# A change to a kernel

A Trainium2 kernel in Tile for eight cores. Each change is traced through the code before it is run; then its result is given, and at the end why.

## The inputs

From the reference program:

~~~python
D_MODEL = 1024
BATCH = 1
SEQ = 1024
DEPTH = 1
MEM_LEN = 256
HEAD_DIM = 64
N_ATTN_HEADS = 8
ROT_DIM = HEAD_DIM // 4
ROPE_THETA = 500000.0
DILATED_PATTERNS = ((128, 1), (512, 4), (2048, 16))
N_RET_HEADS = 4
RET_QK_DIM = 64
RET_V_DIM = 128
RET_CHUNK = 128
RET_THETA = 10000.0
N_MEM_HEADS = 4
MEM_HEAD_DIM = D_MODEL // N_MEM_HEADS
D_FF = 2816
EPS = 1e-6
NEG_INF = -1e30
ATTN_WIDTH = N_ATTN_HEADS * HEAD_DIM
RET_QK_WIDTH = N_RET_HEADS * RET_QK_DIM
RET_WIDTH = N_RET_HEADS * RET_V_DIM
MIX_WIDTH = ATTN_WIDTH + RET_WIDTH
IN_SPLITS = (ATTN_WIDTH, ATTN_WIDTH, ATTN_WIDTH, RET_QK_WIDTH, RET_QK_WIDTH, RET_WIDTH, RET_WIDTH)
IN_COLS = sum(IN_SPLITS)
kernel_name = "hymba_dilated_retention_macaron"
_drawn_inputs = setup_float32
def setup_float32(seed: int = 0) -> dict:
    key = jax.random.key(0)
    ks = jax.random.split(key, 20)
    def w(k, shape, fan_in):
        return jax.random.normal(k, shape, jnp.float32) * (fan_in ** -0.5)
    def gain(k, shape):
        return 1.0 + 0.01 * jax.random.normal(k, shape, jnp.float32)
    L = DEPTH
    return {
        "x": jax.random.normal(ks[0], (BATCH, SEQ, D_MODEL), jnp.float32),
        "mem": jax.random.normal(ks[1], (BATCH, MEM_LEN, D_MODEL), jnp.float32),
        "norm_ffn1": gain(ks[2], (L, D_MODEL)),
        "w_ffn1_in": w(ks[3], (L, D_MODEL, 2 * D_FF), D_MODEL),
        "w_ffn1_out": w(ks[4], (L, D_FF, D_MODEL), D_FF),
        "norm_mix": gain(ks[5], (L, D_MODEL)),
        "w_in": w(ks[6], (L, D_MODEL, IN_COLS), D_MODEL),
        "w_out": w(ks[7], (L, MIX_WIDTH, D_MODEL), MIX_WIDTH),
        "norm_cross": gain(ks[8], (L, D_MODEL)),
        "norm_mem": gain(ks[9], (L, D_MODEL)),
        "w_cq": w(ks[10], (L, D_MODEL, D_MODEL), D_MODEL),
        "w_ckv": w(ks[11], (L, D_MODEL, 2 * D_MODEL), D_MODEL),
        "w_co": w(ks[12], (L, D_MODEL, D_MODEL), D_MODEL),
        "norm_ffn2": gain(ks[13], (L, D_MODEL)),
        "w_ffn2_in": w(ks[14], (L, D_MODEL, 2 * D_FF), D_MODEL),
        "w_ffn2_out": w(ks[15], (L, D_FF, D_MODEL), D_FF),
        "norm_final": gain(ks[16], (D_MODEL,)),
    }
def setup_float32(seed=0):
    import zlib
    import numpy as np
    out = dict(_drawn_inputs(seed))
    spreads = {}
    factors = {'norm_ffn1': 8.0,
     'norm_mix': 6.647,
     'norm_cross': 8.0,
     'norm_mem': 8.0,
     'norm_ffn2': 8.0,
     'norm_final': 5.72}
    for name, (base, spread) in spreads.items():
        noise = np.random.default_rng([zlib.crc32(name.encode()), seed]).standard_normal(out[name].shape)
        drawn = base * np.exp(spread * noise) if base else spread * noise
        out[name] = __import__('jax').numpy.asarray(drawn.astype(out[name].dtype))
    for name, factor in factors.items():
        out[name] = (out[name] * factor).astype(out[name].dtype)
    return out
def setup_inputs():
    return {k: jnp.asarray(v).astype(jnp.bfloat16) for k, v in setup_float32(0).items()}
~~~

## The kernel

This version passes the check below. Parts that the changes do not touch are left out, as marked.

~~~python
import math
import ml_dtypes
import numpy as np
import concourse.bass as bass
from concourse import mybir
ACT = mybir.ActivationFunctionType
OP = mybir.AluOpType
AX = mybir.AxisListType
BF = mybir.dt.bfloat16
F16 = mybir.dt.float16
F32 = mybir.dt.float32
I32 = mybir.dt.int32
ALL = [list(range(8))]
S = 1024
D = 1024
FF = 352
EPS = 1e-6
MASKED = -60000.0
def input_shard_spec():
    return {"w_ffn1_out": (None, ("core_a", "core_b", "hbm"), None),
            "w_ffn2_out": (None, ("core_a", "core_b", "hbm"), None)}
def _tables():
# ... lines 23 to 44 left out
    for base, inv in ((0, ia), (64, ir)):
# ... lines 46 to 54 left out
    for c in range(8):
        lg = math.log1p(-(2.0 ** (-5.0 - c // 2)))
        diff = i[None, :] - i[:, None]
        dec[c, :, 0:128] = np.where(diff >= 0, np.exp(lg * np.maximum(diff, 0)), 0.0) * 0.125
        dec[c, :, 128:256] = 0.125 * np.exp(lg * (i + 1.0))[None, :]
        dec[c, :, 256] = np.exp(lg * (127 - i))
        dec[c, :, 257] = np.exp(lg * 128)
    t["dec"] = dec.astype(np.float32)
    return t
SLACK = [0.0, 0.0, 0.1, 0.2, 0.3, 0.3, 0.3, 0.3, 0.4, 0.4]
class Flow:
    LAT = {"P": 0.2, "A": 0.2, "V": 0.15, "G": 0.1}
    def __init__(self):
        self.clk = {"P": 0.0, "A": 0.0, "V": 0.0, "G": 0.0, "D": 0.0}
        self.wr, self.rd, self.eng, self.alive = {}, {}, {}, {}
        self.tasks = []
    def wrap(self, obj, e):
        flow = self
# ... lines 73 to 75 left out
                def call(*args, **kw):
                    r = fn(*args, **kw)
                    flow.note(e, op, args, kw)
                    return r
# ... lines 80 to 95 left out
    def note(self, e, op, args, kw):
# ... lines 97 to 109 left out
        self.end(e, self.begin(e, outs, ins) + cost, outs, ins)
    def sent(self, dst, src, us):
        t = self.begin("G", [], [src])
        self.clk["G"] = t + 0.05
        self.clk["D"] = max(self.clk["D"], t + 0.5) + us
        self.rd[src] = self.clk["D"] + 0.3
        return self.clk["D"] + 0.4
    def received(self, dst, at):
        self.clk["G"] = max(self.clk["G"], at)
        self.wr[dst], self.eng[dst] = self.clk["G"], "G"
    def ready(self, waits):
# ... lines 121 to 127 left out
        return t
    def add(self, gen, rank, after=(), at=0.0):
        t = {"gen": gen, "rank": rank, "after": list(after), "waits": [at], "done": None}
        self.tasks.append(t)
        return t
    def run(self):
        live = list(self.tasks)
        while live:
            cand = []
            now = self.clk["P"]
            for t in live:
                if all(a["done"] is not None for a in t["after"]):
                    r = max([self.ready(t["waits"])] + [a["done"] for a in t["after"]])
                    cand.append((r, t["rank"], t))
            c = min(cand, key=lambda c: max(c[0], now) + SLACK[c[1]])
            t = c[2]
            waits = next(t["gen"], None)
            if waits is None:
                t["done"] = self.ready(t["waits"])
                live.remove(t)
            else:
                t["waits"] = [w if not isinstance(w, float) else self.clk["P"] + w
                              for w in (waits if isinstance(waits, tuple) else (waits,))]
def kernel(tc, ins, outs):
    nc = tc.nc
    G = nc.gpsimd
# ... lines 154 to 156 left out
    flow = Flow()
    T, A, V = flow.wrap(nc.tensor, "P"), flow.wrap(nc.scalar, "A"), flow.wrap(nc.vector, "V")
    with tc.sbuf_pool(name="sb", bufs=1) as sb, tc.psum_pool(name="ps", bufs=1) as ps:
        def tile(shape, dt, name, tag=None, bufs=None):
            kw = {}
            if bufs:
                kw["bufs"] = bufs
            return sb.tile(shape, dt, name=name, tag=tag or name, **kw)
        banks = {"c": [], "f": []}
        def free(tag):
            nb = 5 if tag == "c" else 3
            if len(banks[tag]) < nb:
                return 0.0
            old = banks[tag][-nb][:].name
            return max(0.0, max(flow.rd.get(old, 0.0), flow.wr.get(old, 0.0)) + 0.1 - flow.clk["P"])
        def bank(dt=F32, n=512, tag="c"):
            nb = 5 if tag == "c" else 3
            t = ps.tile([128, n], dt, name=f"bank{tag}{len(banks[tag])}", tag=tag, bufs=nb)
            if len(banks[tag]) >= nb:
                old = banks[tag][-nb][:].name
                flow.rd[t[:].name] = max(flow.rd.get(old, 0.0), flow.wr.get(old, 0.0)) + 0.1
            banks[tag].append(t)
            return t
        H = [tile([128, 8, 512], F16, f"H{h}") for h in range(2)]
        RP = [tile([128, 8, 512], F16, f"RP{h}") for h in range(2)]
        OR = [tile([128, 8, 64], F16, f"OR{h}") for h in range(2)]
        KV = tile([128, 8, 512], F16, "KV")
        with tc.collective(replica_groups=ALL, sems=35,
                           shared_outs=[t[:] for t in (*H, *RP, *OR, KV)]) as cc:
            sems = list(cc.sems)
            def send(dst, src, **pat):
                s = sems.pop(0)
                inc = cc.remote_dma_broadcast_einops(dst, src, remote_sem=s, **pat)
                at = flow.sent(dst.name, src.name, src.free_size() * (1 if "rearrange" in pat else 8) * 0.000712)
                return s, inc, dst, cc.last_trigger, at
            def recv(x):
                cc.wait_inc(x[0], x[1], acquire=[x[2]])
                flow.received(x[2].name, x[4])
            def gather(dst, src):
                return send(dst, src, repeat="R p f -> S p R f")
            def scatter(dst, src):
                return send(dst, src, rearrange="R p S f -> S p R f")
            loads = []
            gate = [None]
            def load(dst, src, window=2):
                ins_ = nc.sync.dma_start(out=dst, in_=src)
                if len(loads) >= window and window:
                    tc.add_manual_dep(ins_.ins, loads[-window].ins.name, mybir.DependencyInfo(
                        mybir.DependencyClass.Sync, mybir.DependencyReason.DATA), reason="pace")
                if gate[0] is not None:
                    tc.add_manual_dep(ins_.ins, gate[0].ins.name, mybir.DependencyInfo(
                        mybir.DependencyClass.Sync, mybir.DependencyReason.DATA), reason="gate")
                    gate[0] = None
                loads.append(ins_)
                return ins_
            ones = tile([128, 128], BF, "ones")
            G.memset(ones[:], 1.0)
            x0 = tile([128, 1024], BF, "x0", tag="w2k0", bufs=4)
# ... lines 215 to 219 left out
            nrow = tile([48, 128], BF, "nrow")
            def ffn_weights(which, between=None):
                w = tile([128, 16 * FF + 3072], BF, f"wf{which}", tag="wf")
                wi = w[:, 0:16 * FF].rearrange("p (k g n) -> p k g n", k=8, g=2)
# ... lines 224 to 232 left out
                def rest():
                    load(wo[:, 0:2], so[0:256].rearrange("(j p) n -> p j n", p=128))
                    load(wo[0:96, 2], so[256:352])
# ... lines 236 to 244 left out
            eye16 = tile([128, 128], F16, "eye16")
            xT = [tile([128, 8, 64], F32, f"xT{h}") for h in range(2)]
            nw = tile([128, 48], F32, "nw")
            def newton(v, shape, name):
                y = tile(shape, F32, "ny_" + name, tag=f"ny{shape[1]}", bufs=2)
                a = tile(shape, F32, "na_" + name, tag=f"na{shape[1]}", bufs=2)
                V.tensor_scalar(y[:].bitcast(I32), v.bitcast(I32), -0.5, 1597463007.0, OP.mult, OP.add)
                V.tensor_tensor(a[:], y[:], y[:], OP.mult)
                V.tensor_tensor(a[:], a[:], v, OP.mult)
                V.scalar_tensor_tensor(a[:], a[:], -10.0 / 3.0, a[:], OP.add, OP.mult)
                V.scalar_tensor_tensor(y[:], a[:], 5.0, y[:], OP.add, OP.mult)
                return y
            def wcol(i, n):
                return nw[:, 8 * i:8 * i + 8].unsqueeze(2).to_broadcast([128, 8, n])
            def norm(h, i, name, src=None):
                sq = tile([128, 8, 64], BF, f"sq{name}", tag=f"w1k{h}", bufs=7)
                A.activation(sq[:], xT[h][:] if src is None else src, ACT.Square)
                if src is not None:
                    V.tensor_copy(xT[h][:], src)
                xw = tile([128, 8, 64], F32, f"xw{name}", tag=f"w2k{h}", bufs=4)
                V.tensor_tensor(xw[:], xT[h][:], wcol(i, 64), OP.mult)
                yield sq
                p = bank(n=64)
                for k in range(8):
                    T.matmul(p[:], ones[:], sq[:, k], start=k == 0, stop=k == 7)
                v = tile([128, 64], F32, f"v{name}", tag="v64", bufs=2)
                V.tensor_scalar(v[:], p[:], 1.0 / D, EPS, OP.mult, OP.add)
                r = newton(v[:], [128, 64], name)
                hN = tile([128, 8, 64], F16, f"hn{name}", tag=f"hn{h}")
                V.tensor_tensor(hN[:], xw[:], r[:].unsqueeze(1).to_broadcast([128, 8, 64]), OP.mult)
                return hN
            def flat(t):
                return t[:].rearrange("p k t -> p (k t)")
            ag = [None, None]
            def spread(h, hN):
                hv = H[h][:].rearrange("p r (a f) -> p a r f", a=2)
                return [gather(hv[:, a], hN[:, 4 * a:4 * a + 4].rearrange("p k t -> p (k t)")) for a in range(2)]
            def start():
                px = bank(BF, 1024)
                for k in range(8):
                    T.transpose(px[:, k * 128:(k + 1) * 128], x0[:, k * 128:(k + 1) * 128], eyeb[:])
                pn = bank(BF, 48)
                T.transpose(pn[:], nrow[:], eyeb[0:48, 0:48])
                V.tensor_scalar(nw[:], pn[:], 0.375, None, OP.mult)
                pv = px[:].rearrange("p (k t) -> p k t", k=8)
                for h in range(2):
                    hN = yield from norm(h, 0, f"x{h}", pv[:, :, h * 64:(h + 1) * 64])
                    ag[h] = spread(h, hN)
                    yield 0.0
            flow.add(start(), 0)
            flow.run()
            flow.tasks.clear()
            gate[0] = ag[0][1][3]
            w1[2]()
            load(eye16[:], tb["eye16"][:, :])
            m0 = [tile([128, 1024], BF, f"m{i}", tag="w2k0", bufs=4) for i in range(2)]
            for i in range(2):
                load(m0[i][:], ins["mem"][0, i * 128:(i + 1) * 128, :])
            wkv = [tile([128, 8, 128], BF, f"wkv{g}", tag=("Kall", "VG")[g]) for g in range(2)]
            ck = ins["w_ckv"][0].rearrange("(k p) n -> p k n", p=128)
            for g in range(2):
                load(wkv[g][:], ck[:, :, bass.ds(pid * 128 + g * 1024, 128)])
            rot = tile([128, 128], F16, "rot")
            load(rot[:], tb["rot"][:, :])
            wm = tile([128, 8, 512], BF, "wm")
            wir = ins["w_in"][0].rearrange("(k p) n -> p k n", p=128)
            pair = pid // 2
            cos = tile([128, 1024], F16, "cos")
            sin = tile([128, 1024], F16, "sin")
            mask = tile([128, 1024], F16, "mask")
# ... lines 315 to 334 left out
            QA = [tile([128, 512], F16, f"QA{h}") for h in range(2)]
            RQ = [tile([128, 512], F16, f"RQ{h}") for h in range(2)]
            RQD = [tile([128, 512], F16, f"RQD{h}") for h in range(2)]
# ... lines 338 to 341 left out
            kv = {}
            def memory():
                mT = []
                for i in range(2):
                    junk = tile([128, 1024], BF, f"junk{i}", tag="w2k1", bufs=4)
                    ss = tile([128, 1], F32, f"ss{i}")
                    A.activation(junk[:], m0[i][:], ACT.Square, accum_out=ss[:])
                    V.tensor_scalar(ss[:], ss[:], 1.0 / D, EPS, OP.mult, OP.add)
                    r = newton(ss[:], [128, 1], f"mem{i}")
                    mn = tile([128, 1024], F16, f"mn{i}", tag="w2k1", bufs=4)
                    V.tensor_scalar(mn[:], m0[i][:], r[:], None, OP.mult)
                    yield mn
                    pm = bank(F16, 1024)
                    for k in range(8):
                        T.transpose(pm[:, k * 128:(k + 1) * 128], mn[:, k * 128:(k + 1) * 128], eye16[:])
                    mt = tile([128, 8, 128], F16, f"mT{i}", tag="w2k1", bufs=4)
                    V.tensor_tensor(mt[:], pm[:].rearrange("p (k t) -> p k t", k=8), wcol(3, 128), OP.mult)
                    mT.append(mt)
                    yield 0.0
                yield mT[1]
                kvs = tile([128, 512], F16, "kvs")
                p = bank()
                for i in range(2):
                    for k in range(8):
                        T.matmul(p[:, i * 128:(i + 1) * 128], wkv[0][:, k], mT[i][:, k], start=k == 0, stop=k == 7)
                    for k in range(8):
                        T.matmul(p[:, 256 + i * 128:384 + i * 128], mT[i][:, k], wkv[1][:, k],
                                 start=k == 0, stop=k == 7)
                A.copy(kvs[:], p[:])
                kv["s"] = kvs
            def keys():
                s = gather(KV[:], kv["s"][:])
                yield s[4] - flow.clk["P"]
                recv(s)
            def ffn(h, w, name):
                wi, wo, _ = w
                recv(ag[h][0])
                acts = []
                for j in range(3):
                    n = 128 if j < 2 else 96
                    for g in range(2):
                        p = bank(tag="f")
                        if g == 0:
                            pg = p
                        for k in range(8):
                            if j == g == 0 and k == 4:
                                recv(ag[h][1])
                            T.matmul(p[0:n], wi[:, k, g, j * 128:j * 128 + n],
                                     H[h][:, :, k * 64:(k + 1) * 64], start=k == 0, stop=k == 7)
                            if k in (1, 3, 5):
                                yield 0.0
                        if g == 0:
                            th = tile([128, 512], F16, f"th{name}{j}", tag="th", bufs=2)
                            A.activation(th[0:n], pg[0:n], ACT.Tanh, scale=0.5)
                            a = tile([128, 512], F16, f"act{name}{j}", tag=f"act{j}")
                            V.scalar_tensor_tensor(a[0:n], th[0:n], 1.0, pg[0:n], OP.add, OP.mult)
                        else:
                            V.tensor_tensor(a[0:n], a[0:n], p[0:n], OP.mult)
                        yield free("f")
                    acts.append(a)
                part = [tile([128, 8, 2, 64], F16, f"part{name}{a}", tag=f"part{a}") for a in range(4)]
                rp = RP[h][:].rearrange("p r f -> p (r f)").rearrange("p (a r f) -> p a r f", a=4, r=8)
                for m in range(8):
                    p = bank(tag="f")
                    for j in range(3):
                        n = 128 if j < 2 else 96
                        T.matmul(p[:], wo[0:n, j, m * 128:(m + 1) * 128], acts[j][0:n], start=j == 0, stop=j == 2)
                    dst = part[m // 2][:, :, m % 2, :]
                    src = p[:].rearrange("p (s t) -> p s t", s=8)
                    if m % 4 == 3:
                        V.tensor_copy(dst, src)
                    else:
                        A.copy(dst, src)
                    if m % 2:
                        a = m // 2
                        got[h].append(scatter(rp[:, a], part[a][:].rearrange("p s m t -> p s (m t)")))
                    yield free("f")
            got = [[], []]
            def total(h, name):
                rp = RP[h][:].rearrange("p r f -> p (r f)").rearrange("p (a r f) -> p a r f", a=4, r=8)
                todo, got[h] = got[h], []
                for a in range(4):
                    yield max(0.0, todo[a][4] - max(flow.clk["P"], 0.0))
                    recv(todo[a])
                    p = bank(n=128)
                    for r in range(8):
                        T.matmul(p[:], eye16[:], rp[:, a, r], start=r == 0, stop=r == 7)
                    xa = xT[h][:, 2 * a:2 * a + 2, :].rearrange("p k t -> p (k t)")
                    V.scalar_tensor_tensor(xa, p[:], 0.25, xa, OP.mult, OP.add)
            def proj(psum, hN, lhsT, at=0, n=8):
                for c in range(n):
                    for k in range(8):
                        T.matmul(psum[:, (at + c) * 64:(at + c + 1) * 64], lhsT(k, c), hN[:, k],
                                 start=k == 0, stop=k == 7)
            state = tile([128, 128], F32, "state")
            RV = [tile([128, 4, 128], F16, f"RV{h}", tag="RV") for h in range(2)]
            rgs = [tile([128, 512], F16, f"rg{h}", tag="rg") for h in range(2)]
            oT = [tile([128, 512], F16, f"oT{h}") for h in range(2)]
            def lead(h):
                hN = yield from norm(h, 1, f"mix{h}")
                kv[h] = spread(h, hN)
            def front(h):
                yield max(0.0, kv[h][0][4] - flow.clk["P"])
                recv(kv[h][0])
                tok = slice(h * 512, h * 512 + 512)
                def part(m):
                    p = bank()
                    for k in range(8):
                        if m == 0 and k == 4:
                            recv(kv[h][1])
                        T.matmul(p[:], wm[:, k, m * 128:(m + 1) * 128], H[h][:, :, k * 64:(k + 1) * 64],
                                 start=k == 0, stop=k == 7)
                    return p
                def raw(p, name):
                    r = tile([128, 512], F16, f"raw{name}{h}", tag=f"w1k{h}", bufs=7)
                    A.copy(r[:], p[:])
                    t1 = tile([128, 512], F16, f"t1{name}{h}", tag=f"w1k{h}", bufs=7)
                    V.tensor_tensor(t1[:], p[:], cos[:, tok], OP.mult)
                    return r, t1
                def turn(r, name):
                    p = bank()
                    T.matmul(p[:], rot[:], r[:], start=True, stop=True)
                    t2 = tile([128, 512], F16, f"t2{name}{h}", tag=f"w1k{h}", bufs=7)
                    V.tensor_tensor(t2[:], p[:], sin[:, tok], OP.mult)
                    return t2
                if h == 0:
                    kv["K"] = tile([128, 1024], F16, "Kall")
                    kv["V"] = tile([128, 8, 128], F16, "VG")
                Kall, VG = kv["K"], kv["V"]
                kr, t1 = raw(part(0), "k")
                yield 0.0
                qr, u1 = raw(part(1), "q")
                yield kr
                t2 = turn(kr, "k")
                V.tensor_tensor(Kall[:, tok], t1[:], t2[:], OP.add)
                p = part(2)
                ar = tile([128, 512], F16, f"ar{h}", tag=f"w1k{h}", bufs=7)
                A.copy(ar[:], p[:])
                yield qr
                u2 = turn(qr, "q")
                V.tensor_tensor(QA[h][0:64], u1[0:64], u2[0:64], OP.add)
                V.tensor_tensor(RQ[h][64:128], u1[64:128], u2[64:128], OP.add)
                p = part(3)
                vr = tile([128, 512], F16, f"vr{h}", tag=f"w1k{h}", bufs=7)
                A.copy(vr[:], p[:])
                A.copy(rgs[h][64:128], ar[64:128])
                yield vr
                pv = bank(F16, 1024)
                for b in range(4):
                    T.transpose(pv[:, b * 128:(b + 1) * 128], ar[:, b * 128:(b + 1) * 128], eye16[:])
                for b in range(4):
                    T.transpose(pv[:, 512 + b * 128:640 + b * 128], vr[:, b * 128:(b + 1) * 128], eye16[:])
                V.tensor_copy(VG[:, 4 * h:4 * h + 4], pv[:, 0:512].rearrange("p (b x) -> p b x", b=4))
                A.copy(RV[h][:], pv[:, 512:1024].rearrange("p (b x) -> p b x", b=4))
            def attention(h):
                Kall, VG = kv["K"], kv["V"]
                Ps, dgs, PTs = {}, {}, {}
                def scores(b):
                    qb = 4 * h + b
                    nk = 128 * (qb + 1)
                    P = tile([128, 640 + 128 * b], F16, f"P{qb}", tag=f"P{b}")
                    parts = []
                    for i, c0 in enumerate(range(0, nk, 512)):
                        c1 = min(nk, c0 + 512)
                        sc = bank()
                        T.matmul(sc[:, 0:c1 - c0], eye16[:], mask[:, 1024 - nk + c0:1024 - nk + c1],
                                 start=True, stop=False)
                        T.matmul(sc[:, 0:c1 - c0], QA[h][:, b * 128:(b + 1) * 128], Kall[:, c0:c1],
                                 start=False, stop=True)
                        mx = tile([128, 1], F32, f"mx{qb}{i}", tag="mx", bufs=8)
                        V.reduce_max(mx[:], sc[:, 0:c1 - c0], AX.X)
                        parts.append((sc, c0, c1, mx))
                    mx = parts[0][3]
                    if len(parts) == 2:
                        V.tensor_tensor(mx[:], mx[:], parts[1][3][:], OP.max)
                    V.tensor_scalar(mx[:], mx[:], -0.125, None, OP.mult)
                    dens = []
                    for i, (sc, c0, c1, _) in enumerate(parts):
                        den = tile([128, 1], F32, f"den{qb}{i}", tag="den", bufs=8)
                        A.activation(P[:, c0:c1], sc[:, 0:c1 - c0], ACT.Exp, bias=mx[:], scale=0.125, accum_out=den[:])
                        dens.append(den)
                    Ps[b], dgs[b] = P, dens
                def scale(b):
                    qb = 4 * h + b
                    dens = dgs[b]
                    den = dens[0]
                    if len(dens) == 2:
                        V.tensor_tensor(den[:], den[:], dens[1][:], OP.add)
                    V.reciprocal(den[:], den[:])
                    dg = tile([128, 128], F16, f"dg{qb}", tag="dg", bufs=4)
                    A.activation(dg[:], eye16[:], ACT.Copy, scale=den[:])
                    dgs[b] = dg
                def flip(b):
                    nkb = 4 * h + b + 1
                    PT = tile([128, 8, 128], F16, f"PT{h}{b}", tag="PT", bufs=3)
# ... lines 537 to 563 left out
            def retention(h):
# ... lines 565 to 568 left out
                RK = tile([128, 4, 128], F16, f"RK{h}", tag=f"w1k{h}", bufs=7)
# ... lines 570 to 589 left out
                R = tile([128, 4, 128], F32, f"R{h}", tag=f"w2k{h}", bufs=4)
# ... lines 591 to 627 left out
                V.tensor_tensor(oT[h][64:128], gt[64:128], prb[64:128], OP.mult)
            def back(h):
                s = scatter(OR[h][:], oT[h][:].rearrange("p (s t) -> p s t", s=8))
                yield max(0.0, s[4] - flow.clk["P"])
                recv(s)
                py = bank()
                for m in range(8):
                    for c in range(8):
                        T.matmul(py[:, m * 64:(m + 1) * 64], wout[:, c, m * 128:(m + 1) * 128], OR[h][:, c],
                                 start=c == 0, stop=c == 7)
                xf = flat(xT[h])
                V.tensor_tensor(xf, py[:], xf, OP.add)
                yield xT[h]
            def cross(h):
                hN = yield from norm(h, 2, f"cr{h}")
                yield hN
                p = bank()
                proj(p, hN, lambda k, c: wcq[:, k, c * 128:(c + 1) * 128])
                qc = tile([128, 8, 64], F16, f"qc{h}", tag=f"w1k{h}", bufs=7)
                A.copy(qc[:], p[:].rearrange("p (c t) -> p c t", t=64))
                yield qc
                P = tile([64, 4, 256], F16, f"cP{h}", tag=f"w2k{h}", bufs=4)
                den = tile([64, 4], F32, f"cden{h}", tag="cden", bufs=2)
                for g in range(2):
                    sc = bank()
                    for hd in (2 * g, 2 * g + 1):
                        for i in range(2):
                            T.matmul(sc[0:64, hd % 2 * 256:hd % 2 * 256 + 256], qc[:, 2 * hd + i],
                                     KV[:, 2 * hd + i, 0:256], start=i == 0, stop=i == 1)
                    mx = tile([64, 2], F32, f"cmx{h}{g}", tag="cmx", bufs=2)
                    V.reduce_max(mx[:], sc[0:64].rearrange("p (h m) -> p h m", h=2), AX.X)
                    V.tensor_scalar(mx[:], mx[:], -1.0 / 16.0, None, OP.mult)
                    for i in range(2):
                        hd = 2 * g + i
                        A.activation(P[:, hd], sc[0:64, i * 256:(i + 1) * 256], ACT.Exp, bias=mx[:, i:i + 1],
                                     scale=1.0 / 16.0, accum_out=den[:, hd:hd + 1])
                yield P
                V.reciprocal(den[:], den[:])
                dg = tile([64, 4, 64], F16, f"cdg{h}", tag="cdg", bufs=2)
                V.tensor_tensor(dg[:], eye16[0:64, 0:64].unsqueeze(1).to_broadcast([64, 4, 64]),
                                den[:].unsqueeze(2).to_broadcast([64, 4, 64]), OP.mult)
                yield dg
# ... lines 670 to 675 left out
                PT = tile([128, 8, 64], F16, f"cPT{h}", tag=f"w1k{h}", bufs=7)
# ... lines 677 to 692 left out
                V.tensor_tensor(xf, py[:], xf, OP.add)
                yield xT[h]
                hN = yield from norm(h, 4, f"f2{h}")
                ag[h] = spread(h, hN)
                yield max(0.0, ag[h][0][4] - flow.clk["P"])
            def final(h):
                hN = yield from norm(h, 5, f"fin{h}")
                yield hN
                p = bank(F16, 1024)
                for k in range(8):
                    T.transpose(p[0:64, k * 128:(k + 1) * 128], hN[:, k], eye16[:])
                yd = H[h][:].rearrange("p r f -> p (r f)").bitcast(BF).rearrange("p (c r f) -> p c r f", c=2, r=8)
                s = []
                for c in range(2):
                    y = tile([128, 256], BF, f"y{h}{c}", tag="y", bufs=2)
                    A.copy(y[0:64], p[0:64, c * 256:(c + 1) * 256])
                    V.tensor_copy(y[64:128], p[0:64, 512 + c * 256:768 + c * 256])
                    s.append(gather(yd[:, c], y[:]))
                for c in range(2):
                    yield max(0.0, s[c][4] - flow.clk["P"])
                    recv(s[c])
                    for a in range(2):
                        c0 = a * 512 + c * 256
                        nc.sync.dma_start(
                            out=out[h * 512:(h + 1) * 512, c0:c0 + 256].rearrange("(r t) f -> t r f", r=8),
                            in_=yd[a * 64:(a + 1) * 64, c])
            w2 = []
            def second():
                w2.append(ffn_weights(2))
                w2[0][2]()
                return
                yield
            def late(h, name):
                yield from ffn(h, w2[0], name)
            base = flow.clk["P"]
            f1a = flow.add(ffn(0, w1, "1a"), 5, at=base + 4.5)
            mem = flow.add(memory(), 1, at=base + 16.0)
            s1a = flow.add(total(0, "1a"), 1, [f1a])
            le0 = flow.add(lead(0), 1, [s1a])
            fr0 = flow.add(front(0), 1, [le0, mem])
            kvs = flow.add(keys(), 2, [le0, mem])
            f1b = flow.add(ffn(1, w1, "1b"), 9, [f1a])
            s1b = flow.add(total(1, "1b"), 3, [f1b])
            at0 = flow.add(attention(0), 1, [fr0])
            re0 = flow.add(retention(0), 2, [fr0])
            ba0 = flow.add(back(0), 1, [at0, re0])
            cr0 = flow.add(cross(0), 1, [ba0, kvs])
            ld2 = flow.add(second(), 0, [f1b])
            le1 = flow.add(lead(1), 3, [s1b])
            fr1 = flow.add(front(1), 3, [le1, fr0])
            at1 = flow.add(attention(1), 3, [fr1, at0])
            re1 = flow.add(retention(1), 4, [fr1, re0])
            ba1 = flow.add(back(1), 3, [at1, re1])
            cr1 = flow.add(cross(1), 3, [ba1, kvs])
            f2a = flow.add(late(0, "2a"), 8, [cr0, ld2, f1b])
            s2a = flow.add(total(0, "2a"), 6, [f2a])
            fi0 = flow.add(final(0), 6, [s2a])
            f2b = flow.add(late(1, "2b"), 9, [cr1, f2a])
            s2b = flow.add(total(1, "2b"), 1, [f2b])
            flow.add(final(1), 1, [s2b])
            with tc.manual_schedule(engines={mybir.EngineType.PE, mybir.EngineType.Activation,
                                             mybir.EngineType.DVE, mybir.EngineType.Pool}):
                flow.run()
~~~

## The check

Each version is built for the chip and then run in the instruction-level simulator with its race detector on. The run must end, and the outputs must be finite and agree with the reference within bounds. A version can fail by a data race, a semaphore race, a deadlock, NaN or inf, wrong values, a read of memory that it has not written, or a refusal by the build. The simulator fills memory that was never written with NaN and refuses most reads of bytes that still belong to an earlier tile. Tile gives a tile its slot at its first write; tiles of one tag take their slots in the order in which the code first writes them, while other ready work may be reordered; a deadlock over slots is found when the kernel is built. The race detector takes semaphore waits and drains, with what follows from them, as order. Queue order serves between TensorE's matmuls and transposes, except in the row-tile case below; on another engine it does not order a compute instruction's write after an earlier compute instruction's read, whatever the distance. It also counts as data races, when nothing orders them, two engines on one PSUM bank and 32-partition quadrant, reads included; two matmuls from different row tiles of one tiling mode into one bank and quadrant; and two Pool instructions in which different Q7 cores both read or both write the same 16 partitions, the cores being counted from each operand's start partition. A wait on an engine's compute instruction covers its earlier compute instructions. Most reads of SBUF or PSUM bytes last written under another tensor's name are refused, padding included.

## Change 1, to the kernel above

~~~diff
--- before.py
+++ after.py
@@ -61,7 +61,7 @@
         dec[c, :, 257] = np.exp(lg * 128)
     t["dec"] = dec.astype(np.float32)
     return t
-SLACK = [0.0, 0.0, 0.1, 0.2, 0.3, 0.3, 0.3, 0.3, 0.4, 0.4]
+SLACK = [0, 0.0, 0, 0.2, 0.32, 0.3, 0.3, 0.3, 0.43, 0.4]
 class Flow:
     LAT = {"P": 0.2, "A": 0.2, "V": 0.15, "G": 0.1}
     def __init__(self):
@@ -181,7 +181,7 @@
         RP = [tile([128, 8, 512], F16, f"RP{h}") for h in range(2)]
         OR = [tile([128, 8, 64], F16, f"OR{h}") for h in range(2)]
         KV = tile([128, 8, 512], F16, "KV")
-        with tc.collective(replica_groups=ALL, sems=35,
+        with tc.collective(replica_groups=ALL, sems=37,
                            shared_outs=[t[:] for t in (*H, *RP, *OR, KV)]) as cc:
             sems = list(cc.sems)
             def send(dst, src, **pat):
@@ -198,7 +198,7 @@
                 return send(dst, src, rearrange="R p S f -> S p R f")
             loads = []
             gate = [None]
-            def load(dst, src, window=2):
+            def load(dst, src, window=3):
                 ins_ = nc.sync.dma_start(out=dst, in_=src)
                 if len(loads) >= window and window:
                     tc.add_manual_dep(ins_.ins, loads[-window].ins.name, mybir.DependencyInfo(
@@ -256,46 +256,54 @@
                 return y
             def wcol(i, n):
                 return nw[:, 8 * i:8 * i + 8].unsqueeze(2).to_broadcast([128, 8, n])
-            def norm(h, i, name, src=None):
-                sq = tile([128, 8, 64], BF, f"sq{name}", tag=f"w1k{h}", bufs=7)
-                A.activation(sq[:], xT[h][:] if src is None else src, ACT.Square)
-                if src is not None:
-                    V.tensor_copy(xT[h][:], src)
-                xw = tile([128, 8, 64], F32, f"xw{name}", tag=f"w2k{h}", bufs=4)
-                V.tensor_tensor(xw[:], xT[h][:], wcol(i, 64), OP.mult)
+            def norm(h, i, name, t0=0, nt=64):
+                x = xT[h][:, :, t0:t0 + nt]
+                sq = tile([128, 8, nt], BF, f"sq{name}", tag=f"w1k{h}", bufs=7)
+                A.activation(sq[:], x, ACT.Square)
+                xw = tile([128, 8, nt], F32, f"xw{name}", tag=f"w2k{h}", bufs=4)
+                V.tensor_tensor(xw[:], x, wcol(i, nt), OP.mult)
                 yield sq
-                p = bank(n=64)
+                return stats(sq, xw, h, name, nt)
+            def stats(sq, xw, h, name, nt=64):
+                p = bank(n=nt)
                 for k in range(8):
                     T.matmul(p[:], ones[:], sq[:, k], start=k == 0, stop=k == 7)
-                v = tile([128, 64], F32, f"v{name}", tag="v64", bufs=2)
+                v = tile([128, nt], F32, f"v{name}", tag="v64", bufs=2)
                 V.tensor_scalar(v[:], p[:], 1.0 / D, EPS, OP.mult, OP.add)
-                r = newton(v[:], [128, 64], name)
-                hN = tile([128, 8, 64], F16, f"hn{name}", tag=f"hn{h}")
-                V.tensor_tensor(hN[:], xw[:], r[:].unsqueeze(1).to_broadcast([128, 8, 64]), OP.mult)
+                r = newton(v[:], [128, nt], name)
+                hN = []
+                for a in range(2):
+                    t = tile([128, 4, nt], F16, f"hn{name}{a}", tag=f"hn{h}{a}")
+                    V.tensor_tensor(t[:], xw[:, 4 * a:4 * a + 4], r[:].unsqueeze(1).to_broadcast([128, 4, nt]), OP.mult)
+                    hN.append(t)
                 return hN
             def flat(t):
                 return t[:].rearrange("p k t -> p (k t)")
             ag = [None, None]
             def spread(h, hN):
                 hv = H[h][:].rearrange("p r (a f) -> p a r f", a=2)
-                return [gather(hv[:, a], hN[:, 4 * a:4 * a + 4].rearrange("p k t -> p (k t)")) for a in range(2)]
-            def start():
+                return [gather(hv[:, a], flat(hN[a])) for a in range(2)]
+            order = {mybir.EngineType.PE, mybir.EngineType.Activation, mybir.EngineType.DVE, mybir.EngineType.Pool}
+            with tc.manual_schedule(engines=order):
                 px = bank(BF, 1024)
                 for k in range(8):
                     T.transpose(px[:, k * 128:(k + 1) * 128], x0[:, k * 128:(k + 1) * 128], eyeb[:])
                 pn = bank(BF, 48)
                 T.transpose(pn[:], nrow[:], eyeb[0:48, 0:48])
+                pv = px[:].rearrange("p (k t) -> p k t", k=8)
                 V.tensor_scalar(nw[:], pn[:], 0.375, None, OP.mult)
-                pv = px[:].rearrange("p (k t) -> p k t", k=8)
+                sq, xw = [], []
                 for h in range(2):
-                    hN = yield from norm(h, 0, f"x{h}", pv[:, :, h * 64:(h + 1) * 64])
-                    ag[h] = spread(h, hN)
-                    yield 0.0
-            flow.add(start(), 0)
-            flow.run()
-            flow.tasks.clear()
+                    sq.append(tile([128, 8, 64], BF, f"sqx{h}", tag=f"w1k{h}", bufs=7))
+                    xw.append(tile([128, 8, 64], F32, f"xwx{h}", tag=f"w2k{h}", bufs=4))
+                    A.activation(sq[h][:], pv[:, :, h * 64:(h + 1) * 64], ACT.Square)
+                V.tensor_tensor(xw[0][:], pv[:, :, 0:64], wcol(0, 64), OP.mult)
+                ag[0] = spread(0, stats(sq[0], xw[0], 0, "x0"))
+                V.tensor_tensor(xw[1][:], pv[:, :, 64:128], wcol(0, 64), OP.mult)
+                ag[1] = spread(1, stats(sq[1], xw[1], 1, "x1"))
+                for h in range(2):
+                    A.copy(xT[h][:], pv[:, :, h * 64:(h + 1) * 64])
             gate[0] = ag[0][1][3]
-            w1[2]()
             load(eye16[:], tb["eye16"][:, :])
             m0 = [tile([128, 1024], BF, f"m{i}", tag="w2k0", bufs=4) for i in range(2)]
             for i in range(2):
@@ -304,6 +312,7 @@
             ck = ins["w_ckv"][0].rearrange("(k p) n -> p k n", p=128)
             for g in range(2):
                 load(wkv[g][:], ck[:, :, bass.ds(pid * 128 + g * 1024, 128)])
+            w1[2]()
             rot = tile([128, 128], F16, "rot")
             load(rot[:], tb["rot"][:, :])
             wm = tile([128, 8, 512], BF, "wm")
@@ -373,65 +382,80 @@
                 s = gather(KV[:], kv["s"][:])
                 yield s[4] - flow.clk["P"]
                 recv(s)
-            def ffn(h, w, name):
+            def ffn(h, w, name, t0=0, nt=64, na=4):
                 wi, wo, _ = w
-                recv(ag[h][0])
+                if t0 == 0:
+                    recv(ag[h][0])
+                N = 8 * nt
                 acts = []
                 for j in range(3):
                     n = 128 if j < 2 else 96
                     for g in range(2):
-                        p = bank(tag="f")
+                        p = bank(tag="f", n=N)
                         if g == 0:
                             pg = p
                         for k in range(8):
-                            if j == g == 0 and k == 4:
+                            if j == g == t0 == 0 and k == 4:
                                 recv(ag[h][1])
                             T.matmul(p[0:n], wi[:, k, g, j * 128:j * 128 + n],
-                                     H[h][:, :, k * 64:(k + 1) * 64], start=k == 0, stop=k == 7)
+                                     H[h][:, :, k * 64 + t0:k * 64 + t0 + nt], start=k == 0, stop=k == 7)
                             if k in (1, 3, 5):
                                 yield 0.0
                         if g == 0:
-                            th = tile([128, 512], F16, f"th{name}{j}", tag="th", bufs=2)
+                            th = tile([128, N], F16, f"th{name}{j}", tag="th", bufs=2)
                             A.activation(th[0:n], pg[0:n], ACT.Tanh, scale=0.5)
-                            a = tile([128, 512], F16, f"act{name}{j}", tag=f"act{j}")
+                            a = tile([128, N], F16, f"act{name}{j}", tag=f"act{j}")
                             V.scalar_tensor_tensor(a[0:n], th[0:n], 1.0, pg[0:n], OP.add, OP.mult)
                         else:
                             V.tensor_tensor(a[0:n], a[0:n], p[0:n], OP.mult)
                         yield free("f")
                     acts.append(a)
-                part = [tile([128, 8, 2, 64], F16, f"part{name}{a}", tag=f"part{a}") for a in range(4)]
-                rp = RP[h][:].rearrange("p r f -> p (r f)").rearrange("p (a r f) -> p a r f", a=4, r=8)
+                nm = 8 // na
+                part = [tile([128, 8, nm, nt], F16, f"part{name}{a}", tag=f"part{a}") for a in range(na)]
                 for m in range(8):
-                    p = bank(tag="f")
+                    p = bank(tag="f", n=N)
                     for j in range(3):
                         n = 128 if j < 2 else 96
                         T.matmul(p[:], wo[0:n, j, m * 128:(m + 1) * 128], acts[j][0:n], start=j == 0, stop=j == 2)
-                    dst = part[m // 2][:, :, m % 2, :]
+                    a = m // nm
+                    dst = part[a][:, :, m % nm, :]
                     src = p[:].rearrange("p (s t) -> p s t", s=8)
-                    if m % 4 == 3:
+                    if m == 7:
                         V.tensor_copy(dst, src)
                     else:
                         A.copy(dst, src)
-                    if m % 2:
-                        a = m // 2
-                        got[h].append(scatter(rp[:, a], part[a][:].rearrange("p s m t -> p s (m t)")))
+                    if m % nm == nm - 1:
+                        got[h].append(scatter(inbox(h, t0, nt, na)[:, a], part[a][:].rearrange("p s m t -> p s (m t)")))
                     yield free("f")
             got = [[], []]
-            def total(h, name):
-                rp = RP[h][:].rearrange("p r f -> p (r f)").rearrange("p (a r f) -> p a r f", a=4, r=8)
+            def inbox(h, t0, nt, na):
+                return RP[h][:].rearrange("p r f -> p (r f)")[:, t0 * 64:(t0 + nt) * 64].rearrange(
+                    "p (a r f) -> p a r f", a=na, r=8)
+            def total(h, name, t0=0, nt=64, na=4, tree=0):
+                rp = inbox(h, t0, nt, na)
                 todo, got[h] = got[h], []
-                for a in range(4):
+                nm = 8 // na
+                n = nm * nt
+                for a in range(na):
                     yield max(0.0, todo[a][4] - max(flow.clk["P"], 0.0))
                     recv(todo[a])
-                    p = bank(n=128)
-                    for r in range(8):
-                        T.matmul(p[:], eye16[:], rp[:, a, r], start=r == 0, stop=r == 7)
-                    xa = xT[h][:, 2 * a:2 * a + 2, :].rearrange("p k t -> p (k t)")
-                    V.scalar_tensor_tensor(xa, p[:], 0.25, xa, OP.mult, OP.add)
+                    src, left = rp[:, a], 8
+                    for lv in range(tree):
+                        left //= 2
+                        t = tile([128, left, n], F16, f"s{lv}{name}{a}", tag=f"w1k{h}", bufs=7)
+                        V.tensor_tensor(t[:], src[:, 0:left], src[:, left:2 * left], OP.add)
+                        src = t[:]
+                    if tree:
+                        yield t
+                    p = bank(n=n)
+                    for r in range(left):
+                        T.matmul(p[:], eye16[:], src[:, r], start=r == 0, stop=r == left - 1)
+                    xa = xT[h][:, nm * a:nm * a + nm, t0:t0 + nt]
+                    V.scalar_tensor_tensor(xa, p[:].rearrange("p (k t) -> p k t", t=nt), 0.25, xa, OP.mult, OP.add)
             def proj(psum, hN, lhsT, at=0, n=8):
                 for c in range(n):
                     for k in range(8):
-                        T.matmul(psum[:, (at + c) * 64:(at + c + 1) * 64], lhsT(k, c), hN[:, k],
+                        T.matmul(psum[:, (at + c) * 64:(at + c + 1) * 64], lhsT(k, c), hN[k // 4][:, k % 4],
                                  start=k == 0, stop=k == 7)
             state = tile([128, 128], F32, "state")
             RV = [tile([128, 4, 128], F16, f"RV{h}", tag="RV") for h in range(2)]
@@ -504,21 +528,20 @@
                     for i, c0 in enumerate(range(0, nk, 512)):
                         c1 = min(nk, c0 + 512)
                         sc = bank()
-                        T.matmul(sc[:, 0:c1 - c0], eye16[:], mask[:, 1024 - nk + c0:1024 - nk + c1],
-                                 start=True, stop=False)
                         T.matmul(sc[:, 0:c1 - c0], QA[h][:, b * 128:(b + 1) * 128], Kall[:, c0:c1],
-                                 start=False, stop=True)
+                                 start=True, stop=True)
                         mx = tile([128, 1], F32, f"mx{qb}{i}", tag="mx", bufs=8)
-                        V.reduce_max(mx[:], sc[:, 0:c1 - c0], AX.X)
+                        V.tensor_tensor_reduce(sc[:, 0:c1 - c0], sc[:, 0:c1 - c0],
+                                               mask[:, 1024 - nk + c0:1024 - nk + c1], -0.125, 3.0e38,
+                                               OP.add, OP.min, accum_out=mx[:])
                         parts.append((sc, c0, c1, mx))
                     mx = parts[0][3]
                     if len(parts) == 2:
-                        V.tensor_tensor(mx[:], mx[:], parts[1][3][:], OP.max)
-                    V.tensor_scalar(mx[:], mx[:], -0.125, None, OP.mult)
+                        V.tensor_tensor(mx[:], mx[:], parts[1][3][:], OP.min)
                     dens = []
                     for i, (sc, c0, c1, _) in enumerate(parts):
                         den = tile([128, 1], F32, f"den{qb}{i}", tag="den", bufs=8)
-                        A.activation(P[:, c0:c1], sc[:, 0:c1 - c0], ACT.Exp, bias=mx[:], scale=0.125, accum_out=den[:])
+                        A.activation(P[:, c0:c1], sc[:, 0:c1 - c0], ACT.Exp, bias=mx[:], scale=-1.0, accum_out=den[:])
                         dens.append(den)
                     Ps[b], dgs[b] = P, dens
                 def scale(b):
@@ -640,11 +663,11 @@
                 yield xT[h]
             def cross(h):
                 hN = yield from norm(h, 2, f"cr{h}")
-                yield hN
+                yield hN[1]
                 p = bank()
                 proj(p, hN, lambda k, c: wcq[:, k, c * 128:(c + 1) * 128])
                 qc = tile([128, 8, 64], F16, f"qc{h}", tag=f"w1k{h}", bufs=7)
-                A.copy(qc[:], p[:].rearrange("p (c t) -> p c t", t=64))
+                A.activation(qc[:], p[:].rearrange("p (c t) -> p c t", t=64), ACT.Copy, scale=1.0 / 16.0)
                 yield qc
                 P = tile([64, 4, 256], F16, f"cP{h}", tag=f"w2k{h}", bufs=4)
                 den = tile([64, 4], F32, f"cden{h}", tag="cden", bufs=2)
@@ -655,12 +678,11 @@
                             T.matmul(sc[0:64, hd % 2 * 256:hd % 2 * 256 + 256], qc[:, 2 * hd + i],
                                      KV[:, 2 * hd + i, 0:256], start=i == 0, stop=i == 1)
                     mx = tile([64, 2], F32, f"cmx{h}{g}", tag="cmx", bufs=2)
-                    V.reduce_max(mx[:], sc[0:64].rearrange("p (h m) -> p h m", h=2), AX.X)
-                    V.tensor_scalar(mx[:], mx[:], -1.0 / 16.0, None, OP.mult)
+                    V.reduce_max(mx[:], sc[0:64].rearrange("p (h m) -> p h m", h=2), AX.X, negate=True)
                     for i in range(2):
                         hd = 2 * g + i
                         A.activation(P[:, hd], sc[0:64, i * 256:(i + 1) * 256], ACT.Exp, bias=mx[:, i:i + 1],
-                                     scale=1.0 / 16.0, accum_out=den[:, hd:hd + 1])
+                                     accum_out=den[:, hd:hd + 1])
                 yield P
                 V.reciprocal(den[:], den[:])
                 dg = tile([64, 4, 64], F16, f"cdg{h}", tag="cdg", bufs=2)
@@ -695,61 +717,67 @@
                 hN = yield from norm(h, 4, f"f2{h}")
                 ag[h] = spread(h, hN)
                 yield max(0.0, ag[h][0][4] - flow.clk["P"])
-            def final(h):
-                hN = yield from norm(h, 5, f"fin{h}")
-                yield hN
+            def final(h, name, t0=0, nt=64):
+                hN = yield from norm(h, 5, f"fin{name}", t0, nt)
+                yield hN[1]
                 p = bank(F16, 1024)
                 for k in range(8):
-                    T.transpose(p[0:64, k * 128:(k + 1) * 128], hN[:, k], eye16[:])
-                yd = H[h][:].rearrange("p r f -> p (r f)").bitcast(BF).rearrange("p (c r f) -> p c r f", c=2, r=8)
+                    T.transpose(p[0:nt, k * 128:(k + 1) * 128], hN[k // 4][:, k % 4], eye16[:])
+                nq = 128 // nt
+                w = 1024 // nq // 2
+                yd = H[h][:].rearrange("p r f -> p (r f)").bitcast(BF)[:, t0 * 64:(t0 + nt) * 64].rearrange(
+                    "p (c r f) -> p c r f", c=2, r=8)
                 s = []
                 for c in range(2):
-                    y = tile([128, 256], BF, f"y{h}{c}", tag="y", bufs=2)
-                    A.copy(y[0:64], p[0:64, c * 256:(c + 1) * 256])
-                    V.tensor_copy(y[64:128], p[0:64, 512 + c * 256:768 + c * 256])
+                    y = tile([128, w], BF, f"y{name}{c}", tag="y", bufs=2)
+                    for q in range(nq):
+                        e = V.tensor_copy if q % 2 else A.copy
+                        e(y[q * nt:(q + 1) * nt], p[0:nt, (2 * q + c) * w:(2 * q + c + 1) * w])
                     s.append(gather(yd[:, c], y[:]))
+                rows = out[h * 512:(h + 1) * 512].rearrange("(r t) f -> t r f", r=8)[t0:t0 + nt]
                 for c in range(2):
                     yield max(0.0, s[c][4] - flow.clk["P"])
                     recv(s[c])
-                    for a in range(2):
-                        c0 = a * 512 + c * 256
-                        nc.sync.dma_start(
-                            out=out[h * 512:(h + 1) * 512, c0:c0 + 256].rearrange("(r t) f -> t r f", r=8),
-                            in_=yd[a * 64:(a + 1) * 64, c])
+                    for q in range(nq):
+                        nc.sync.dma_start(out=rows[:, :, (2 * q + c) * w:(2 * q + c + 1) * w],
+                                          in_=yd[q * nt:(q + 1) * nt, c])
             w2 = []
             def second():
+                gate[0] = kv[1][1][3]
                 w2.append(ffn_weights(2))
                 w2[0][2]()
                 return
                 yield
-            def late(h, name):
-                yield from ffn(h, w2[0], name)
+            def late(h, name, *sub):
+                yield from ffn(h, w2[0], name, *sub)
             base = flow.clk["P"]
-            f1a = flow.add(ffn(0, w1, "1a"), 5, at=base + 4.5)
-            mem = flow.add(memory(), 1, at=base + 16.0)
-            s1a = flow.add(total(0, "1a"), 1, [f1a])
-            le0 = flow.add(lead(0), 1, [s1a])
+            f1a = flow.add(ffn(0, w1, "1a"), 0, at=base + 4.5)
+            mem = flow.add(memory(), 3, at=base + 18.0)
+            s1a = flow.add(total(0, "1a"), 4, [f1a])
+            le0 = flow.add(lead(0), 6, [s1a])
             fr0 = flow.add(front(0), 1, [le0, mem])
             kvs = flow.add(keys(), 2, [le0, mem])
             f1b = flow.add(ffn(1, w1, "1b"), 9, [f1a])
-            s1b = flow.add(total(1, "1b"), 3, [f1b])
-            at0 = flow.add(attention(0), 1, [fr0])
-            re0 = flow.add(retention(0), 2, [fr0])
+            s1b = flow.add(total(1, "1b"), 5, [f1b])
+            at0 = flow.add(attention(0), 3, [fr0])
+            re0 = flow.add(retention(0), 7, [fr0])
             ba0 = flow.add(back(0), 1, [at0, re0])
-            cr0 = flow.add(cross(0), 1, [ba0, kvs])
-            ld2 = flow.add(second(), 0, [f1b])
+            cr0 = flow.add(cross(0), 2, [ba0, kvs])
             le1 = flow.add(lead(1), 3, [s1b])
+            ld2 = flow.add(second(), 3, [le1])
             fr1 = flow.add(front(1), 3, [le1, fr0])
             at1 = flow.add(attention(1), 3, [fr1, at0])
             re1 = flow.add(retention(1), 4, [fr1, re0])
-            ba1 = flow.add(back(1), 3, [at1, re1])
+            ba1 = flow.add(back(1), 8, [at1, re1])
             cr1 = flow.add(cross(1), 3, [ba1, kvs])
             f2a = flow.add(late(0, "2a"), 8, [cr0, ld2, f1b])
-            s2a = flow.add(total(0, "2a"), 6, [f2a])
-            fi0 = flow.add(final(0), 6, [s2a])
-            f2b = flow.add(late(1, "2b"), 9, [cr1, f2a])
-            s2b = flow.add(total(1, "2b"), 1, [f2b])
-            flow.add(final(1), 1, [s2b])
-            with tc.manual_schedule(engines={mybir.EngineType.PE, mybir.EngineType.Activation,
-                                             mybir.EngineType.DVE, mybir.EngineType.Pool}):
+            s2a = flow.add(total(0, "2a", 0, 64, 4, 2), 6, [f2a])
+            fi0 = flow.add(final(0, "0"), 7, [s2a])
+            f2b = flow.add(late(1, "2b", 0, 32, 2), 8, [cr1, f2a])
+            s2b = flow.add(total(1, "2b", 0, 32, 2), 6, [f2b])
+            fi1 = flow.add(final(1, "1", 0, 32), 6, [s2b])
+            f2c = flow.add(late(1, "2c", 32, 32, 2), 8, [f2b])
+            s2c = flow.add(total(1, "2c", 32, 32, 2), 1, [f2c, s2b])
+            flow.add(final(1, "2", 32, 32), 1, [s2c])
+            with tc.manual_schedule(engines=order):
                 flow.run()
~~~

### Trace

1. Hunks in order.
 - `SLACK`: scheduling numbers only.
 - `sems` 35 to 37; `load` window 2 to 3.
 - `norm` split into `norm` and `stats`; hN becomes two tiles with tags `hn{h}0`, `hn{h}1`; token range t0, nt added.
 - `start()` becomes inline code under `tc.manual_schedule`; xT is now copied last, by A.
 - `w1[2]()` moves behind the m0 and wkv loads.
 - `ffn` and `total` take t0, nt, na; `inbox` cuts RP; optional V tree with tag w1k.
 - `proj` indexes `hN[k // 4][:, k % 4]`.
 - Scores: the mask matmul becomes `V.tensor_tensor_reduce` in place on PSUM.
 - `cross`: 1/16 moved into qc, and `negate=True`.
 - `final` gets a token range; yd is a part of H.
 - Task list: f2b, s2b, fi1, f2c, s2c and a last final; `second` sets `gate[0]`.

2. Semaphores. First spreads 4, `keys` 1, f1a 4, f1b 4, two `lead` spreads 4, two `back` scatters 2, two `cross` spreads 4, f2a 4, f2b 2, f2c 2, and three finals with 2 each make 6. The sum is 37, and each `sems.pop(0)` gets its own semaphore.

3. Inline start. px is one bank, 1024 bf16 being 2 KiB. A reads it for both Squares, V for xw and A again for xT. Two engines on one bank must be ordered by a dependency; this is tile-tracked work, and both read only after the transposes. `stats(sq[0], xw[0], 0, "x0")` reads bytes written just above it. xT is first read by `total`, after both `A.copy(xT[h][:], ...)`. Nothing reads xT early.

4. Slots. Tag w2k0 has 4: x0, xwx0, m0, m1. The next, xwmix0, needs x0 released, and its only readers are the px transposes. The wf slot passes to wf2 in `second`, after le1, hence after s1b and f1b. `kv[1][1][3]` exists then, because le1 ran `kv[h] = spread(h, hN)`. No cycle appears. The w1k tree tiles hold 1024 B and 512 B, within the 1 KiB slot of sq.

5. Scores. Does V read two PSUM tensors? No: sc is PSUM and mask is SBUF, which suits the Trainium skill's VectorE PSUM rule. The output is fp32. It gives u = -0.125(s+mask) and mx = min u; Exp with scale -1 and bias mx gives exp(0.125(s+mask) - max). With two parts `OP.min` joins them. The maths is kept, and `start=True, stop=True` goes with the lone matmul.

6. Cross. qc is scaled by 1/16, the negated maximum is the bias, and Exp has unit scale: same function. `proj` and the final transposes cover k 0..7 as tiles 0,0,0,0,1,1,1,1.

7. RP parts. For t0=0, nt=32, na=2 `inbox` takes flat 0:2048 as a=2, r=8, f=128. For t0=32 it takes 2048:4096, disjoint. part is [128,8,4,32], whose scatter source is [128,8,128]. m=0 goes to part 0 slot 0, m=3 sends part 0, m=7 sends part 1. xa is [128,4,32] against p [128,128] split by t=32. Shapes agree.

8. `todo, got[h] = got[h], []`: can s2b take f2c's entries? Both become candidates when f2b is done. s2b has rank 6 (0.3) and f2c rank 8 (0.43), so s2b's first step runs first and takes the two 2b entries. s2c waits on f2c and s2b, and finds the two 2c entries.

9. Final with nt=32: nq=4, w=128. Columns reach (2*3+1+1)*128 = 1024. y starts are 0, 32, 64, 96. yd is flat 0:2048 as c=2, r=8, f=128; `rows` gives [32,8,128] on both sides. Sizes fit.

10. What else lives in those H[1] bytes? fi1 gathers into `H[h][:].rearrange("p r f -> p (r f)").bitcast(BF)[:, t0 * 64:(t0 + nt) * 64]`, which is flat 0:2048, rows r = 0..3 with all 512 columns. f2c reads `H[h][:, :, k * 64 + t0:k * 64 + t0 + nt]` with t0=32: for k=0 columns 32:64, for k=4 columns 288:320, for k=7 columns 480:512, in every r 0..7. So flat 32:64, 544:576 and so on lie inside fi1's destination. RP was split so that halves are disjoint; H is not split by token in that way.

11. Is there an order? fi1 has the predecessor s2b only; f2c has f2b only. Neither lists the other, so `Flow.run` decides. f2c's input stage yields after k = 1, 3, 5 and per bank, so fi1 can cut in anywhere. The last reads of H[1] are at j=2, g=1, k=7.

12. Rough clock from f2b's PE end, using about 0.107 us for 256 columns (the costs in `note` are left out). f2c's input stage is 48 matmuls, about 5.1 us, plus about 0.5 us for banks and about 1.2 us of interleaved `total` and `stats` work: near 6.8 us. For s2b the last copy is done near 0.5, and `sent` adds 0.05 + 0.5 + 0.73 + 0.4, arriving near 2.2. Sums and the xT add end near 3.2, Square near 3.8, stats, Newton and the hN products near 5.5 to 6. fi1's next step then emits transposes, copies and both gathers at once. That is ahead of the last f2c reads by this estimate, though the margin is about a microsecond.

13. If the gather is emitted first, a peer's ready state can cover only the reads already emitted. The remaining f2c matmuls that are emitted before `recv(s[c])` read H[1] while remote cores write it: nothing in the printed lines orders them. If all f2c input reads are emitted first, the access history can cover them and the bytes are dead.

14. Weighing. Counts, shapes, slots, score signs and `got` all close. The riskiest access is fi1's gather into H[1] beside f2c's reads. Only emission order protects it, and the estimate leans to an overlap, which would first be met as a data race and otherwise as wrong values. The left-out cost lines keep this uncertain, so the forecast is a narrow lean to the race.

Verdict before the run: it fails with a data race (chance of passing: 45 in 100).

### Result

The version failed with a data race.

~~~text
concourse.bass_interp.WorkerRaceCondition: Worker process crashed during simulation: 1 (exit code 1), 3 (exit code 1), 4 (exit code 1), 5 (exit code 1), 7 (exit code 1), 8 (exit code 1)
Worker 1 raised bass_rust.RaceCondition: Multi-core race on H1_103: prior op issued by core 0, current op issued by core 2 (detected on core 0)
WRITE(H1_103) without proper synchronization with prior op READ(H1_103) which is core 0 PE instruction #2474, but this WRITE is only synchronized with core 0 PE instructions through #2336.
Prior Instruction I-2314 :  PE Matmult out=[dt.float32@bankf61_2309_set:[[256, 96], [1, 256]]] in=[dt.float16@H1_103_set+288:[[4096, 128], [512, 8], [1, 32]], dt.bfloat16@wf2_971_set+3424:[[8704, 128], [1, 96]]] start_tensor_calc=False stop_tensor_calc=False tile_size=(128, 128) tile_position=(0, 0) ldweights=False  layer=timed_kernel
Current Instruction I-2330 :  PL RemoteDMABroadcastHostgenTriggerAnt wait:S[DVE_88]>=256 out=[dt.bfloat16@H1_103_set:[[4096, 128], [1, 1024]]] in=[dt.bfloat16@y10_2325_set:[[128, 128], [1, 128]]] contiguous_bytes=256 remote_sem=132 remote_sem_name=collective_31_88 local_sem_update=SyncUpdate(sync_type='semaphore', id=138, ant_name='DMAHOSTGEN0_88', update_mode='sem-add-imm', update_value=16, update_reg=None) src_stride_d=0 src_stride_i=262144 src_stride_j=0 dst_stride_s=256 dst_stride_i=262144 dst_stride_j=0 dim_i=128 dim_j=1 dst_shared=False cce=0 cce_dtype=0 replica_group_size=8 port_peer_on [cut]
Prior Instruction Traceback:
File "kernel.py", line 783, in kernel
flow.run()
File "kernel.py", line 144, in run
waits = next(t["gen"], None)
File "kernel.py", line 752, in late
yield from ffn(h, w2[0], name, *sub)
File "kernel.py", line 400, in ffn
T.matmul(p[0:n], wi[:, k, g, j * 128:j * 128 + n],
File "kernel.py", line 77, in call
r = fn(*args, **kw)
~~~

## Trying a fix

Steps 10 to 13 found it: I-2314 reads `H1_103_set+288`, which is k=4 with t0=32, for f2c. I-2330, the `y10` gather, writes elements 0:1024 and covers PE only through #2336, not #2474. `RP[1]` 0:2048 is already consumed by s2b, so it can receive `yd`.

~~~diff
--- before.py
+++ after.py
@@ -726,5 +726,5 @@
                 nq = 128 // nt
                 w = 1024 // nq // 2
-                yd = H[h][:].rearrange("p r f -> p (r f)").bitcast(BF)[:, t0 * 64:(t0 + nt) * 64].rearrange(
+                yd = RP[h][:].rearrange("p r f -> p (r f)").bitcast(BF)[:, t0 * 64:(t0 + nt) * 64].rearrange(
                     "p (c r f) -> p c r f", c=2, r=8)
                 s = []
~~~

Each final follows the `total` that read exactly its `RP` range, and f2c scatters only into 2048:4096 while fi1 uses 0:2048. Size, dtype view and semaphore count stay. `H[1]` keeps its data for f2c. The remaining risks are a slot deadlock or race among the two finals of half 1, which the first fault could have hidden, and a slightly moved emission order. A pass is likely. Chance of passing: 82 in 100.

The patched version failed with a data race.

~~~text
concourse.bass_interp.WorkerRaceCondition: Worker process crashed during simulation: 1 (exit code 1), 2 (exit code 1), 3 (exit code 1), 5 (exit code 1), 6 (exit code 1), 7 (exit code 1), 8 (exit code 1)
Worker 1 raised bass_rust.RaceCondition: Multi-core race on RP0_104: prior op issued by core 0, current op issued by core 5 (detected on core 0)
WRITE(RP0_104) without proper synchronization with prior op READ(RP0_104) which is core 0 DVE instruction #224, but this WRITE is only synchronized with core 0 DVE instructions through #220.
Prior Instruction I-2013 : DVE TensorTensor wait:S[DMAHOSTGEN3_88]>=96 out=[dt.float16@s02a1_2012_set:[[512, 128], [1, 512]]] in=[dt.float16@RP0_104_set+1024:[[4096, 128], [1, 512]], dt.float16@RP0_104_set+1536:[[4096, 128], [1, 512]]] op=AluOpType.add  update:S[DVE_88]++1 layer=timed_kernel
[cut]
~~~

### A second try, on top of the first

The first fault on `H[1]` no longer shows, but the new home fell short. I-2013 is s2a's `s02a1` read of `RP[0]` elements 1024:2048. The current instruction is cut; the only printed later write there is fi0's gather c=0, over 0:2048. Core 0's #220 fits f2a's `m == 7` copy, and #221 to #224 fit two tree adds, the xT add and I-2013. Core 5 thus knows core 0 only through received partials, which precede its sums. A destination must be dead on every core before the partials that the final consumed were sent. `H[0]` meets that for fi0: f2a's reads feed its scatters. For half 1, `KV` does: both crosses read it before f2b, and it has H's size. `RP[1]` repeats the slip.

~~~diff
--- before.py
+++ after.py
@@ -726,5 +726,5 @@
                 nq = 128 // nt
                 w = 1024 // nq // 2
-                yd = RP[h][:].rearrange("p r f -> p (r f)").bitcast(BF)[:, t0 * 64:(t0 + nt) * 64].rearrange(
+                yd = (H[0], KV)[h][:].rearrange("p r f -> p (r f)").bitcast(BF)[:, t0 * 64:(t0 + nt) * 64].rearrange(
                     "p (c r f) -> p c r f", c=2, r=8)
                 s = []
~~~

fi0 returns to `H[0]`, whose reads end before the 2a partials leave. fi1 and the last final take 0:2048 and 2048:4096 of `KV`, read only in the crosses, whose results feed the 2b inputs on every core. `KV` is in `shared_outs`; no size or count changes. The risks are a reader of `KV` in left-out lines of `cross`, likely only matmuls, and a fault of the two last finals hidden until now. Chance of passing: 86 in 100.

The patched version passed the check.

The run confirms `(H[0], KV)[h]` in the simulator; the patched version was not run on a chip. The patch cures the fault and gives up no overlap. Making `fi1` wait for `s2c` would be another place, at the price of the overlap; it was not run. The first try's "so it can receive `yd`" is false: s2b's end on one core does not cover its peers' reads. That `KV` is read only in the crosses is partly a guess at left-out lines. The second try's "whose results feed the 2b inputs on every core" holds for `cross(1)` only. `cross(0)` feeds the 2a inputs, and its printed `KV` reads are matmuls that stand on the TensorE queue before those of `f2b`, so they too precede the 2b partials. Its "must be dead on every core before the partials that the final consumed were sent" is too strict as a rule: any signal that the sender waits for and that follows the peer's last read would serve.

## Why change 1 failed

Rule, from both messages: a remote write must be synchronised with the owner's reads. A read that the owner has emitted earlier is not enough.

Before, `final(1)` followed a whole-`ffn` `total`, so each peer's scatter came after all its H1 reads. The change lets `fi1` gather after the 2b partials, while `f2c` on a peer still reads H1. Likely arithmetic: with two PE instructions per matmul, 45 of `f2c`, 16 of `total` and 8 of `stats` make 138 = 2474-2336, so order ends at the last `f2b` output matmul.

The second fault has the same rule: a partial that has arrived says nothing of its sender's later sums from `RP`.

On a chip harm is possible. Ids fit a cut after k=5: matmul 2315, bank 2316, transposes 2317 to 2324, tile 2325, copies 2326 to 2329, trigger 2330. Then k=6 and k=7 read H1 after the trigger, and a lagging core could read output bytes. No chip run shows this.

The trace in hindsight. The forecast was right. Steps 10 and 11 decided it: the overlap in H1, and `fi1` following `s2b` only, which says nothing of a peer's `f2c` reads. The 37 semaphores, the slot and shape counts recount correctly.

Step 13 is false: "If all f2c input reads are emitted first, the access history can cover them". The named k=4 read was emitted before the trigger and was still uncovered. The first try's run shows it again with the tree read of RP0. Step 14's "Only emission order protects it" is false too.

Step 12 rested on left-out cost lines and a guess. It also counts 0.05 into the arrival, but `sent` puts that only on the `G` clock, so its sum is 0.5 + 0.73 + 0.4; the arrival moves only to about 2.1. Its lean, that the gathers precede the last reads, fits the ids, which leave k=6 and k=7.

To carry over. Before a remote write goes into a buffer that peers read, check that every peer's last read of those bytes precedes a signal the sender waits for. A phase split so that one half's result goes into a buffer the other half still reads is one such case. An earlier place in the emitted order is not enough, and a buffer that the sending core has finished with may still be read by a peer.
